# A change to a kernel

A Trainium2 kernel in raw Bass. Each change is traced through the code before it is run; then its result is given, and at the end why.

## The inputs

From the reference program:

~~~python
D_MODEL = 1024
BATCH = 1
SEQ = 256
DEPTH = 2
N_MIXERS = 2
N_LAYERS_A = (DEPTH + 1) // 2
N_LAYERS_B = DEPTH // 2
A_HEADS = 4
A_QK_DIM = D_MODEL // (2 * A_HEADS)
A_V_DIM = D_MODEL // A_HEADS
A_CHUNK = 128
A_HQ = A_HEADS * A_QK_DIM
A_HV = A_HEADS * A_V_DIM
A_IN_COLS = 2 * A_HQ + 2 * A_HV + 2 * A_HEADS
B_HEADS = 8
B_HEAD_DIM = D_MODEL // (2 * B_HEADS)
B_V_DIM = 2 * B_HEAD_DIM
B_ROT_DIM = B_HEAD_DIM // 4
ROPE_THETA = 500000.0
Q_BLOCK = 128
B_IN_COLS = 3 * D_MODEL
N_EXPERTS = 16
N_GROUPS = 4
EXPERTS_PER_GROUP = N_EXPERTS // N_GROUPS
TOP_K = 2
D_EXPERT = 512
MOE_BLOCK = 128
EPS = 1e-6
RW_HEADS = 8
RW_HEAD = 64
RW_DIM = RW_HEADS * RW_HEAD
RW_LORA_W = 64
RW_LORA_A = 64
RW_LORA_G = 128
RW_SPLITS = [RW_DIM, 2 * RW_DIM, 3 * RW_DIM, 3 * RW_DIM + RW_LORA_W,
             3 * RW_DIM + RW_LORA_W + RW_LORA_A]
SG_GROUPS = 4
SG_CHUNK = 128
SG_GROUP_DIM = 128
SG_DIM = SG_GROUPS * SG_GROUP_DIM
AB_IN_DIM = AB_SHIFT_DIM + 2 * SG_DIM
MLA_HEADS = 16
def setup_inputs(seed=0):
    out = dict(first_inputs(seed))
    for name, value in second_inputs(seed + 1).items():
        if name != "x":
            out[name + "_2"] = value
    return out
def setup_inputs(seed=0):
    import zlib
    import numpy as np
    out = dict(_drawn_inputs(seed))
    spreads = {}
    factors = {'a_h_norm': 3.146,
     'b_q_norm': 5.425,
     'b_k_norm': 7.773,
     'b_lam_k1': 2.699,
     'b_lam_k2': 3.351,
     'b_o_norm': 3.678,
     'rw_w2_2': 8.0,
     'rw_a0_2': 2.877,
     'rw_k_k_2': 8.0,
     'rw_k_a_2': 4.887,
     'rw_gn_g_2': 8.0,
     'rw_gn_b_2': 7.707,
     'sg_ln_g_2': 8.0,
     'sg_ln_b_2': 8.0,
     'sg_b_2': 2.749,
     'mla_q_norm_2': 8.0,
     'mla_kv_norm_2': 8.0,
     'moe_b_group_2': 8.0,
     'moe_b_expert_2': 8.0}
    for name, (base, spread) in spreads.items():
        noise = np.random.default_rng([zlib.crc32(name.encode()), seed]).standard_normal(out[name].shape)
        drawn = base * np.exp(spread * noise) if base else spread * noise
        out[name] = jnp.asarray(drawn.astype(out[name].dtype))
    for name, factor in factors.items():
        out[name] = (out[name] * factor).astype(out[name].dtype)
    return out
~~~

## The kernel

This version passes the check below. Parts that the changes do not touch are left out, as marked.

~~~python
from contextlib import ExitStack, contextmanager
import math
import numpy as np
import concourse.bass as bass
from concourse import mybir
F32 = mybir.dt.float32
I32 = mybir.dt.int32
ALU = mybir.AluOpType
ACT = mybir.ActivationFunctionType
AX_X = mybir.AxisListType.X
P = 128
D = 1024
KT = D // P
S = 256
# ... lines 15 to 29 left out
CAP = 64
MAXLEFT = 2 * S // CAP
def shape_constants():
# ... lines 33 to 40 left out
    c["iota"] = np.broadcast_to(np.arange(S)[None, :], (P, S))
# ... lines 42 to 115 left out
def linker(eng, sem):
    count = [0]
    def link(ins):
        count[0] += 1
        ins.then_inc(sem, 1)
        eng.wait_ge(sem, count[0])
    return link
def warm(C, func):
    return C.nc.scalar.activation(C.small[:, WARM_COL:WARM_COL + 1], C.small[:, ONE_COL:ONE_COL + 1], func)
class Chip:
    def __init__(self, nc, t, ctx, cnames):
# ... lines 127 to 132 left out
        self.big = sb("scratch", [P, NBUF * BUF])
        self.B = [self.big[:, i * BUF:(i + 1) * BUF] for i in range(NBUF)]
        self.PS = ctx.enter_context(nc.psum_tensor("PS", [P, 8, BANK], F32))
# ... lines 136 to 139 left out
        self.left = sb("left", [1, 20], I32)
# ... lines 141 to 188 left out
def project(C, tag, tiles, units, evict, on="act", nb=4, loads=(), late={}, late_evict=None,
# ... lines 190 to 196 left out
    with stage(nc, tag, "chain summed evicted late_evicted aside reply landed") as (
            block, chain, summed, evicted, late_evicted, aside, reply, landed):
# ... lines 199 to 245 left out
        if late or vector:
            @block.vector
            def _(dve):
                link = linker(dve, chain)
# ... lines 250 to 259 left out
def cm_tiles(C, u, x, cols=None, m=P, kt=KT, at=0):
# ... lines 261 to 264 left out
def tm_tiles(C, u, x, kt=KT, cols=slice(None)):
# ... lines 266 to 268 left out
def norm(C, tag, src, groups, per, mat, n, eps, sq, out, post=None, affine=None, center=None, floor=None,
# ... lines 270 to 279 left out
    with stage(nc, tag, "chain mean_sum centered squared square_sum logged root scaled landed") as (
            block, chain, mean_sum, centered, squared, square_sum, logged, root, scaled, landed):
# ... lines 282 to 290 left out
        def _(dve):
            link = linker(dve, chain)
# ... lines 293 to 360 left out
def modulated_norm(C, tag, gain, shift, scale, loads=()):
# ... lines 362 to 369 left out
def layer_norm(C, tag, src, g, b, loads=()):
# ... lines 371 to 387 left out
def ada_unit(C, pe, at, u, last_u=11):
# ... lines 389 to 400 left out
        last = C.nc.vector.tensor_scalar(acc, w[:, k, :], c, None, ALU.mult) if k == 0 else \
# ... lines 402 to 405 left out
def ada_finish(C, tag, l, units=0, first=0, n=12):
# ... lines 407 to 409 left out
    with stage(nc, tag, "chain summed taken turned") as (block, chain, summed, taken, turned):
# ... lines 411 to 415 left out
        def _(act):
            act.wait_ge(summed, 1)
            nc.scalar.copy(rows, C.PS[:, ADA_BANK, :]).then_inc(taken, 1)
        @block.tensor
        def _(pe):
# ... lines 421 to 424 left out
            pe.wait_ge(taken, 1)
# ... lines 426 to 429 left out
        def _(dve):
            link = linker(dve, chain)
# ... lines 432 to 434 left out
            link(nc.vector.tensor_reduce(m.rearrange("p (u j) -> p u j", j=4), got, AX_X, ALU.add))
# ... lines 436 to 445 left out
def attention(C, tag, items, scale, causal, maps, scores, values, combine, buf, mask):
# ... lines 447 to 449 left out
    W = maps * 2 * P
    E = [buf[:, i * W:(i + 1) * W].rearrange("p (m k) -> p m k", m=maps) for i in range(3)]
# ... lines 452 to 458 left out
    with stage(nc, tag, "chain scored limit expd probs transposed probs_T pv_done out") as (
            block, chain, scored, limit, expd, probs, transposed, probs_T, pv_done, out):
        @block.tensor
        def _(pe):
            for i in range(n + 3):
# ... lines 464 to 473 left out
                if 2 <= i < n + 2:
# ... lines 475 to 478 left out
                    for b in range(nks[j]):
                        last = nc.tensor.transpose(C.PS[:, 2 + j % 2, b * P:(b + 1) * P],
                                                   E[j % 3][:, 0, b * P:(b + 1) * P], C.ident[:, :])
# ... lines 482 to 495 left out
        def _(dve):
            link = linker(dve, chain)
            for i in range(n + 1):
                if i < n:
# ... lines 500 to 506 left out
                    link(nc.vector.tensor_reduce(mx[i % 3], bank(i, 0, nk * P), AX_X, ALU.max))
                    nc.vector.tensor_scalar(mx[i % 3], mx[i % 3], -scale, None, ALU.mult).then_inc(limit, 1)
                if i >= 1:
                    j = i - 1
                    e, s = E[j % 3], sm[j % 3]
# ... lines 512 to 521 left out
        def _(act):
            warm(C, ACT.Exp)
            for i in range(n + 3):
                if i < n:
# ... lines 526 to 528 left out
                    for m in range(maps):
                        last = nc.scalar.activation(E[i % 3][:, m, 0:nks[i] * P], C.PS[:, 6 * (i % 2) + m, 0:nks[i] * P],
# ... lines 531 to 558 left out
def mlstm(C):
# ... lines 560 to 607 left out
    with stage(nc, "ml_gate", "chain abs_z log1p u_ready u_T") as (block, chain, abs_z, log1p, u_ready, u_T):
        @block.vector
        def _(dve):
            link = linker(dve, chain)
# ... lines 612 to 648 left out
    with stage(nc, "ml_mix", "chain bcast clamped expd scored weighted summed taken") as (
            block, chain, bcast, clamped, expd, scored, weighted, summed, taken):
# ... lines 651 to 654 left out
        def _(pe):
            def start(h):
                if h >= 2:
                    pe.wait_ge(taken, h - 1)
# ... lines 659 to 665 left out
            for h in range(4):
# ... lines 667 to 671 left out
                if h:
                    pe.wait_ge(taken, h)
# ... lines 674 to 682 left out
        def _(dve):
            link = linker(dve, chain)
# ... lines 685 to 691 left out
            for h in range(4):
# ... lines 693 to 709 left out
                dve.sem_inc(taken, 1)
# ... lines 711 to 731 left out
def diff_attention(C):
# ... lines 733 to 751 left out
    c2 = float(np.float32(np.round((2 * math.pi - c1) * 2 ** 21) / 2 ** 21))
    c3 = float(np.float32(2 * math.pi - c1 - c2))
    half = float(np.nextafter(np.float32(math.pi), np.float32(0)))
    def tables(dve, link, evicted, aside, reply):
# ... lines 756 to 764 left out
        for i in range(2):
            a, b = lamr[:, 128 * i:128 * i + 64], lamr[:, 128 * i + 64:128 * i + 128]
            link(nc.vector.tensor_tensor(a, a, b, ALU.mult))
            link(nc.vector.tensor_reduce(lam[:, i:i + 1], a, AX_X, ALU.add))
# ... lines 769 to 789 left out
def norm_rope(C, tag, parts, rot, cos, sin):
# ... lines 791 to 798 left out
    with stage(nc, tag, "chain squared square_sum logged root normed scaled turned roped") as (
            block, chain, squared, square_sum, logged, root, normed, scaled, turned, roped):
# ... lines 801 to 832 left out
        def _(dve):
            link = linker(dve, chain)
# ... lines 835 to 889 left out
                               wkv[:, k, g * 1024:(g + 1) * 1024].rearrange("p (h c) -> p h c", c=P)[:, :, 64:128])
                              for k in range(2)], P, 512))
    kind = [i for i in range(len(tiles)) if i not in late]
    def evict(act, i, ps):
        i = kind.index(i)
        if i < 16:
            return nc.scalar.copy(QS[i // 8][0:96, i % 8, :], ps)
        if i < 32:
            return nc.scalar.copy(KS[(i - 16) // 8][0:64, i % 8, :], ps)
        g, tt = divmod(i - 32, 2)
        return nc.scalar.copy(V[:, tt, g * 512:(g + 1) * 512], ps)
    r = slice(64, 96)
    T = tiles3(C.B[7])
    order = sorted(late)
    def late_evict(link, i, ps):
        j = order.index(i) - 1
        if j < 0:
            link(nc.vector.tensor_tensor(T[r, 0, :], ps[r, :], sin[r, :], ALU.mult))
            link(nc.vector.tensor_tensor(kpe[r, :], kpe[r, :], cos[r, :], ALU.mult))
            link(nc.vector.tensor_tensor(kpe[r, :], kpe[r, :], T[r, 0, :], ALU.add))
            for g in range(2):
                last = nc.vector.tensor_copy(KS[g][r, :, :], kpe[r, :].unsqueeze(1).to_broadcast([32, 8, S]))
            return last
        x = QS[j // 4][r, 2 * (j % 4):2 * (j % 4) + 2, :]
        tmp = T[r, 2 * (j % 4):2 * (j % 4) + 2, :]
        wide = lambda y: y[r, :].unsqueeze(1).to_broadcast([32, 2, S])
        link(nc.vector.tensor_tensor(tmp, ps[r, :].rearrange("p (h t) -> p h t", t=S), wide(sin), ALU.mult))
        link(nc.vector.tensor_tensor(x, x, wide(cos), ALU.mult))
        return nc.vector.tensor_tensor(x, x, tmp, ALU.add)
    project(C, "mla_qkv", tiles, 2, evict, nb=8, late=late, late_evict=late_evict)
    attention(C, "mla_att", [(h, qb) for h in range(16) for qb in range(TT)], 96 ** -0.5, True, 1,
              lambda h, mm, qb, nk: [(QS[h // 8][0:96, h % 8, qb * P:(qb + 1) * P], KS[h // 8][0:96, h % 8, 0:nk * P])],
              lambda h, kb: [(V[:, kb, h * 64:(h + 1) * 64], 64, 0)],
              (lambda h, qb: O[64 * (h % 2):64 * (h % 2) + 64, h // 2:h // 2 + 1, qb * P:(qb + 1) * P], None),
              C.big[:, 7 * BUF:9 * BUF], mask)
    T = tiles3(C.B[0])
    project(C, "mla_out", cm_tiles(C, 0, O) + cm_tiles(C, 1, O), 2, add_alpha(C, T), on="dve")
    return T
def cross_attention_loads(C):
    return [(tiles3(C.B[5]), C.t["mem_T"])]
def cross_attention(C, tag):
    nc = C.nc
    M = tiles3(C.B[5])
    Q, K_ = tiles3(C.B[1]), tiles3(C.B[2])
    V = C.B[3].rearrange("p (t v) -> p t v", t=TT)
    O = tiles3(C.B[4])
    tiles = cm_tiles(C, 0, C.X) + cm_tiles(C, 1, C.X) + cm_tiles(C, 2, M) + cm_tiles(C, 3, M) \
        + tm_tiles(C, 4, M) + tm_tiles(C, 5, M)
    def evict(act, i, ps):
        if i < 8:
            return nc.scalar.copy(Q[:, i, :], ps)
        if i < 16:
            return nc.scalar.copy(K_[:, i - 8, :], ps)
        a, tt = divmod(i - 16, 2)
        return nc.scalar.copy(V[:, tt, a * 512:(a + 1) * 512], ps)
    project(C, tag + "in", tiles, 6, evict)
    attention(C, tag + "att", [(h, qb) for h in range(4) for qb in range(TT)], 256 ** -0.5, False, 1,
              lambda h, mm, qb, nk: [(Q[:, 2 * h + k, qb * P:(qb + 1) * P], K_[:, 2 * h + k, :]) for k in range(2)],
              lambda h, kb: [(V[:, kb, h * 256 + x * P:h * 256 + (x + 1) * P], P, x) for x in range(2)],
              (lambda h, qb: O[:, 2 * h:2 * h + 2, qb * P:(qb + 1) * P], None), C.big[:, 5 * BUF:7 * BUF], None)
    T = tiles3(C.B[0])
    project(C, tag + "out", cm_tiles(C, 0, O) + cm_tiles(C, 1, O), 2, add_alpha(C, T), on="dve")
    return T
class Moe:
    def __init__(self, C, E):
        self.E, self.cap = E, CAP
        self.htok = C.B[6].rearrange("p (t d) -> p t d", t=TT)
        self.yacc = tiles3(C.B[7])
        b = C.big[:, 8 * BUF:10 * BUF]
        self.xg = b[:, 0:1024].rearrange("p (k c) -> p k c", k=KT)
        self.yg = b[:, 1024:2048]
        self.gT = b[:, 2048:2048 + S]
        self.gT_next = b[:, 3840:3840 + S]
        self.pick = b[:, 2304:2560].rearrange("p (t c) -> p t c", t=TT)
        self.sil = b[:, 2560:3072]
        self.actT = b[:, 3072:3584].rearrange("p (f c) -> p f c", f=4)
        self.pick_w = b[:, 3584:3840].rearrange("p (t c) -> p t c", t=TT)
        self.act = C.act_rows[:, :]
        w = E + 2
        self.rank = C.route[:, 0:2 * w].rearrange("p (t e) -> p t e", t=TT)
# ... lines 970 to 975 stand in the diff
def pick_first(nc, link, v, iota1, hot, tmp, mx, shape):
    link(nc.vector.tensor_reduce(mx, v, AX_X, ALU.max))
    link(nc.vector.tensor_tensor(tmp, v, mx.unsqueeze(2).to_broadcast(shape), ALU.is_equal))
    link(nc.vector.scalar_tensor_tensor(tmp, tmp, -1000.0, iota1.unsqueeze(1).to_broadcast(shape), ALU.mult, ALU.add))
    link(nc.vector.tensor_reduce(mx, tmp, AX_X, ALU.min))
    link(nc.vector.tensor_tensor(hot, tmp, mx.unsqueeze(2).to_broadcast(shape), ALU.is_equal))
def route_loads(C, M, w_router, rows, NL):
    b = C.B[4]
    wr = b[:, 0:KT * NL].rearrange("p (k n) -> p k n", k=KT)
    return [(wr[:, :, a:a + w.shape[1]], w.rearrange("(k p) n -> p k n", p=P)) for a, w in w_router] \
        + rows(b[:, 288:288 + NL]) + [(b[:, 384:384 + P], C.const("key_lt")), (M.iota, C.const("iota"))]
def moe1_loads(C):
    return route_loads(C, Moe(C, 16), [(0, C.t["w_router"])], lambda br: [(br, C.row("router_bias"))], 16)
def moe2_loads(C, l):
    t = C.t
    return route_loads(C, Moe(C, 32), [(0, t["moe_w_group_2"][l]), (4, t["moe_w_expert_2"][l])],
                       lambda br: [(br[:, 0:4], C.row("moe_b_group_2", 4 * l, 4)),
                                   (br[:, 4:36], C.row("moe_b_expert_2", 32 * l, 32))], 36)
def route(C, tag, M, X, hier):
    nc = C.nc
    E, G = M.E, 4
    per = E // G
    NL = E + G if hier else E
    b = C.B[4]
    wr = b[:, 0:KT * NL].rearrange("p (k n) -> p k n", k=KT)
    br = b[:, 288:288 + NL]
    lt = b[:, 384:384 + P]
    o = [512]
    def take(n, w=None):
        at = o[0]
        o[0] += TT * n
        return b[:, at:at + TT * n].rearrange("p (t n) -> p t n", t=TT)
    lg, sc = take(NL), take(NL)
    tmp, h1, h2, mk, sel, gs = take(E), take(E), take(E), take(E), take(E), take(E)
    pair = take(24)
    gtmp, ghot = take(G), take(G)
    mx, s1, s2, s3 = (take(1).rearrange("p t n -> p (t n)") for _ in range(4))
    cnt = take(E)
    iota1 = C.small[:, 32:32 + E]
    ghot_in = b[:, 1900:1912]
    sh, gsh = [P, TT, E], [P, TT, G]
    with stage(nc, tag, "chain logits sig chosen ranks ex") as (block, chain, logits, sig, chosen, ranks, ex):
        @block.tensor
        def _(pe):
            for tt in range(TT):
                for k in range(KT):
                    last = nc.tensor.matmul(C.PS[:, tt, 0:NL], X[:, k, tt * P:(tt + 1) * P], wr[:, k, :],
                                            start=(k == 0), stop=(k == KT - 1))
            last.then_inc(logits, 1)
            for tt in range(TT):
                for k in range(KT):
                    last = nc.tensor.transpose(C.PS[:, 4 + 2 * tt + k // 4, (k % 4) * P:(k % 4 + 1) * P],
                                               X[:, k, tt * P:(tt + 1) * P], C.ident[:, :])
            last.then_inc(logits, 1)
            pe.wait_ge(chosen, 1)
            nc.tensor.matmul(C.PS[:, 2, 0:E], lt, sel[:, 0, :], start=True, stop=True)
            nc.tensor.matmul(C.PS[:, 2, 64:64 + E], lt, sel[:, 1, :], start=True, stop=False)
            nc.tensor.matmul(C.PS[:, 2, 64:64 + E], C.ones[:, :], sel[:, 0, :], start=False, stop=True)
            for tt in range(TT):
                last = nc.tensor.matmul(C.PS[:, 3, 0:E], C.ones[:, :], sel[:, tt, :], start=(tt == 0), stop=(tt == 1))
            last.then_inc(ranks, 1)
        @block.scalar
        def _(act):
            act.wait_ge(logits, 1)
            lps = C.PS[:, 0:2, 0:NL]
            if hier:
                nc.scalar.copy(lg, lps).then_inc(sig, 1)
            else:
                nc.scalar.activation(lg, lps, ACT.Sigmoid).then_inc(sig, 1)
            act.wait_ge(logits, 2)
            for tt in range(TT):
                nc.scalar.copy(M.htok[:, tt, :], C.PS[:, 4 + 2 * tt:6 + 2 * tt, :].rearrange("p b n -> p (b n)"))
            if hier:
                act.wait_ge(ex, 1)
                nc.scalar.activation(ghot_in[:, 0:10], ghot_in[:, 0:10], ACT.Exp).then_inc(sig, 1)
        @block.vector
        def _(dve):
            link = linker(dve, chain)
            dve.wait_ge(sig, 1)
            link(nc.vector.tensor_scalar(iota1, M.iota[:, 0:E], 1001.0, None, ALU.add))
            link(nc.vector.tensor_tensor(sc, lg, br.unsqueeze(1).to_broadcast([P, TT, NL]), ALU.add))
            if hier:
                gsc, esc = sc[:, :, 0:G], sc[:, :, G:NL]
            else:
                esc = sc
                gsc = gtmp
                v = sc.rearrange("p t (g e) -> p (t g) e", e=per)
                pv = pair.rearrange("p t n -> p (t n)")[:, 0:48].rearrange("p (g n) -> p g n", n=6)
                TG = TT * G
                link(nc.vector.tensor_tensor(pv[:, :, 0:3], v[:, :, 1:4], v[:, :, 0:1].to_broadcast([P, TG, 3]), ALU.add))
                link(nc.vector.tensor_tensor(pv[:, :, 3:5], v[:, :, 2:4], v[:, :, 1:2].to_broadcast([P, TG, 2]), ALU.add))
                link(nc.vector.tensor_tensor(pv[:, :, 5:6], v[:, :, 3:4], v[:, :, 2:3], ALU.add))
                link(nc.vector.tensor_reduce(gsc.rearrange("p t g -> p (t g)"), pv, AX_X, ALU.max))
            gt = gs[:, :, 0:G]
            if hier:
                link(nc.vector.tensor_reduce(s3, gsc, AX_X, ALU.max))
                gin = ghot_in[:, 0:8].rearrange("p (t g) -> p t g", t=TT)
                link(nc.vector.tensor_tensor(gin, gsc, s3.unsqueeze(2).to_broadcast(gsh), ALU.subtract))
            pick_first(nc, link, gsc, iota1[:, 0:G], ghot, gt, mx, gsh)
            link(nc.vector.tensor_scalar(gt, ghot, 1.0, -NEG, ALU.subtract, ALU.mult))
            for tt in range(TT):
                g3 = lambda x: x[:, tt, :].rearrange("p (g e) -> p g e", e=per)
                link(nc.vector.tensor_tensor(g3(mk), g3(esc), ghot[:, tt, :].unsqueeze(2).to_broadcast([P, G, per]), ALU.mult))
                link(nc.vector.tensor_tensor(g3(mk), g3(mk), gt[:, tt, :].unsqueeze(2).to_broadcast([P, G, per]), ALU.add))
            if hier:
                link(nc.vector.tensor_reduce(s1, mk, AX_X, ALU.max))
            pick_first(nc, link, mk, iota1, h1, tmp, mx, sh)
            link(nc.vector.scalar_tensor_tensor(mk, h1, 2 * NEG, mk, ALU.mult, ALU.add))
            if hier:
                link(nc.vector.tensor_reduce(s2, mk, AX_X, ALU.max))
                link(nc.vector.tensor_tensor(ghot_in[:, 8:10], s2, s1, ALU.subtract))
                dve.sem_inc(ex, 1)
            pick_first(nc, link, mk, iota1, h2, tmp, mx, sh)
            link(nc.vector.tensor_tensor(sel, h1, h2, ALU.add))
            dve.sem_inc(chosen, 1)
            link(nc.vector.memset(M.gate[:, :, E:E + 2], 0.0))
            link(nc.vector.memset(M.rank[:, :, E:E + 2], -1.0))
            gate = M.gate[:, :, 0:E]
            if hier:
                dve.wait_ge(sig, 2)
                e2 = ghot_in[:, 8:10]
                link(nc.vector.tensor_reduce(s1, ghot_in[:, 0:8].rearrange("p (t g) -> p t g", t=TT), AX_X, ALU.add))
                link(nc.vector.tensor_scalar(s2, e2, 1.0, None, ALU.add))
                link(nc.vector.tensor_tensor(s1, s1, s2, ALU.mult))
                link(nc.vector.reciprocal(s1, s1))
                link(nc.vector.tensor_tensor(s2, s1, e2, ALU.mult))
                link(nc.vector.tensor_tensor(gate, h1, s1.unsqueeze(2).to_broadcast(sh), ALU.mult))
                link(nc.vector.tensor_tensor(tmp, h2, s2.unsqueeze(2).to_broadcast(sh), ALU.mult))
                link(nc.vector.tensor_tensor(gate, gate, tmp, ALU.add))
            else:
                link(nc.vector.tensor_tensor(tmp, lg, sel, ALU.mult))
                link(nc.vector.tensor_reduce(s1, tmp, AX_X, ALU.add))
                link(nc.vector.reciprocal(s1, s1))
                link(nc.vector.tensor_tensor(gate, tmp, s1.unsqueeze(2).to_broadcast(sh), ALU.mult))
            dve.wait_ge(ranks, 1)
            rank = M.rank[:, :, 0:E]
# ... lines 1112 to 1138 stand in the diff
            col = bass.ds(e + x, 1)
            c = slice(64 * x, 64 * x + 64)
            nc.vector.tensor_scalar(M.pick[:, tt, c], M.iota[:, 0:64], M.rank[:, tt, col], None, ALU.is_equal)
            last = nc.vector.tensor_scalar(M.pick_w[:, tt, c], M.iota[:, 0:64], M.rank[:, tt, col], M.gate[:, tt, col],
                                           ALU.is_equal, ALU.mult)
    last.then_inc(done, 1)
def gather(C, M, w, done):
    nc = C.nc
    for k in range(KT):
        for tt in range(TT):
            nc.tensor.matmul(C.PS[:, k // 4, (k % 4) * P:(k % 4) * P + w], M.htok[:, tt, k * P:(k + 1) * P],
                             M.pick[:, tt, 0:w], start=(tt == 0), stop=(tt == 1))
    for tt in range(TT):
        last = nc.tensor.transpose(C.PS[0:w, 3, tt * P:(tt + 1) * P], M.pick_w[:, tt, 0:w], C.ident[:, :])
    last.then_inc(done, 1)
def take_gathered(C, M, w, done):
    nc = C.nc
    for g in range(2):
        nc.scalar.copy(M.xg[:, 4 * g:4 * g + 4, 0:w], C.PS[:, g, :].rearrange("p (k c) -> p k c", c=P)[:, :, 0:w])
    nc.scalar.copy(M.gT_next[0:w, :], C.PS[0:w, 3, 0:S]).then_inc(done, 1)
def row_product(C, x, ws, bank, col=slice(None)):
    nc = C.nc
    n = x.shape[1]
    for k in range(n):
        for i, w in enumerate(ws):
            last = nc.tensor.matmul(C.PS[64 * i:64 * i + 64, bank, :], x[:, k, 64 * i:64 * i + 64], w[:, k, col],
                                    start=(k == 0), stop=(k == n - 1))
    return last
def turn_act(C, M, w, bank):
    nc = C.nc
    for f in range(4):
        last = nc.tensor.transpose(C.PS[:, bank, f * P:f * P + w], M.act[0:w, f * P:(f + 1) * P], C.ident[0:w, 0:w])
    return last
def scatter_quarter(C, M, q, w, bank, gT):
    nc = C.nc
    for j in range(2):
        d = 2 * q + j
        last = nc.tensor.matmul(C.PS[:, bank, j * S:(j + 1) * S], M.yg[0:w, d * P:(d + 1) * P], gT[0:w, :],
                                start=True, stop=True)
    return last
def accumulate(C, M, q, bank, done):
    nc = C.nc
    y = M.yacc[:, 2 * q:2 * q + 2, :].rearrange("p j t -> p (j t)")
    nc.vector.tensor_tensor(y, y, C.PS[:, bank, :], ALU.add).then_inc(done, 1)
def experts(C, tag, M, sources):
    nc = C.nc
# ... lines 1185 to 1193 stand in the diff
                for j in range(6):
                    v = u0 + RING + j
                    src = sources[j // 2](2 * i + (2 + j % 2))
                    sp.wait_ge(C.slot_free[v % RING], i + v // RING)
                    sp.dma_start(C.unit(v), src).then_inc(C.slot_loaded[v % RING], 16)
            C.refill(sp, u0 + 6 * (pairs - 1), 6)
        @block.tensor
        def _(pe):
            def arrived(i, j):
                for u in (u0 + j, u0 + j + 1):
                    pe.wait_ge(C.slot_loaded[u % RING], i * 16 + 16 * (u // RING + 1))
            def scatter(p):
                pe.wait_ge(y_taken, 2 * p + 2)
                pe.wait_ge(added, 4 * p + 1)
                for q in range(4):
                    if q == 3:
                        pe.wait_ge(added, 4 * p + 2)
                    scatter_quarter(C, M, q, P, SB[q], M.gT).then_inc(scattered, 1)
            pe.wait_ge(picked, 1)
            gather(C, M, P, gathered)
            with pe.Fori(0, pairs) as p:
                pe.wait_ge(taken, p + 1)
                arrived(p, 0)
                row_product(C, M.xg, [C.unit(u0), C.unit(u0 + 1)], 2).then_inc(gate_done, 1)
                arrived(p, 2)
                row_product(C, M.xg, [C.unit(u0 + 2), C.unit(u0 + 3)], 3).then_inc(up_done, 1)
                scatter(p)
                pe.wait_ge(act_ready, p + 1)
                turn_act(C, M, P, 4).then_inc(act_turned, 1)
                pe.wait_ge(picked, p + 2)
                gather(C, M, P, gathered)
                pe.wait_ge(actT_ready, p + 1)
                pe.wait_ge(added, 4 * p + 4)
                arrived(p, 4)
                for half in range(2):
                    row_product(C, M.actT, [C.unit(u0 + 4), C.unit(u0 + 5)], 5 + half,
                                slice(half * 512, (half + 1) * 512)).then_inc(down_done, 1)
            scatter(pairs)
        @block.scalar
        def _(act):
            act.wait_ge(gathered, 1)
            take_gathered(C, M, P, taken)
            with act.Fori(0, pairs) as p:
                act.wait_ge(gate_done, p + 1)
                for j in range(2):
                    act.sem_inc(C.freed(u0 + j), 1)
                nc.scalar.activation(M.sil, C.PS[:, 2, :], ACT.Silu).then_inc(silu_done, 1)
                act.wait_ge(act_turned, p + 1)
                nc.scalar.copy(M.actT, C.PS[:, 4, :].rearrange("p (f c) -> p f c", c=P)).then_inc(actT_ready, 1)
                act.wait_ge(gathered, p + 2)
                nc.scalar.copy(M.gT, M.gT_next).then_inc(gT_moved, 1)
                act.wait_ge(gT_moved, p + 1)
                take_gathered(C, M, P, taken)
                for half in range(2):
                    act.wait_ge(down_done, 2 * p + (half + 1))
                    if half:
                        for j in range(4, 6):
                            act.sem_inc(C.freed(u0 + j), 1)
# ... lines 1252 to 1261 stand in the diff
                dve.wait_ge(silu_done, p + 1)
                dve.wait_ge(up_done, p + 1)
                for j in range(2, 4):
                    dve.sem_inc(C.freed(u0 + j), 1)
                nc.vector.tensor_tensor(M.act, M.sil, C.PS[:, 3, :], ALU.mult).then_inc(act_ready, 1)
                for q in range(4):
                    dve.wait_ge(scattered, 4 * p + (q + 1))
                    accumulate(C, M, q, SB[q], added)
            for q in range(4):
                dve.wait_ge(scattered, 4 * pairs + q + 1)
                accumulate(C, M, q, SB[q], added)
    C.used += 6 * pairs
def experts_left(C, tag, M, sources):
    nc = C.nc
    names = "gate_in up_in down_in picked gathered taken gate_done silu_done act_ready act_turned actT_ready down_done y_taken scattered added"
    with stage(nc, tag, names) as (block, gate_in, up_in, down_in, picked, gathered, taken, gate_done, silu_done, act_ready, act_turned,
                                   actT_ready, down_done, y_taken, scattered, added):
        def blocks(eng, body):
            count = eng.value_load(M.left[0:1, 0:1], min_val=0, max_val=MAXLEFT)
            with eng.If(count > 0):
                with eng.Fori(0, count) as n:
                    body(n)
        def entry(eng, at, n, top):
            return eng.value_load(M.left[0:1, bass.ds(n + at, 1)], min_val=0, max_val=top)
        @block.sync
        def _(sp):
            def body(n):
                e = entry(sp, 1, n, M.E - 1)
                srcs = [s(e) for s in sources]
                sp.wait_ge(down_done, n + 1)
                for dst, src, loaded in zip(M.ow, srcs, (gate_in, up_in, down_in)):
                    sp.dma_start(dst, src).then_inc(loaded, 16)
            blocks(sp, body)
        @block.tensor
        def _(pe):
            pe.sem_inc(down_done, 1)
            def body(n):
                pe.wait_ge(added, n + 1)
                pe.wait_ge(picked, n + 1)
                gather(C, M, 64, gathered)
                pe.wait_ge(taken, n + 1)
                pe.wait_ge(gate_in, n * 16 + 16)
                row_product(C, M.xg, [M.ow[0]], 2)
                pe.wait_ge(up_in, n * 16 + 16)
                row_product(C, M.xg, [M.ow[1]], 3).then_inc(gate_done, 1)
                pe.wait_ge(act_ready, n + 1)
                turn_act(C, M, P, 4).then_inc(act_turned, 1)
                pe.wait_ge(actT_ready, n + 1)
                pe.wait_ge(down_in, n * 16 + 16)
                row_product(C, M.actT, [M.ow[2]], 5, slice(0, 512))
                row_product(C, M.actT, [M.ow[2]], 6, slice(512, 1024)).then_inc(down_done, 1)
                pe.wait_ge(y_taken, n + 1)
                for q in range(4):
                    last = scatter_quarter(C, M, q, 64, q, M.gT_next)
                last.then_inc(scattered, 1)
            blocks(pe, body)
        @block.scalar
        def _(act):
            def body(n):
                act.wait_ge(gathered, n + 1)
                take_gathered(C, M, 64, taken)
                act.wait_ge(gate_done, n + 1)
                nc.scalar.activation(M.sil[0:64, :], C.PS[0:64, 2, :], ACT.Silu).then_inc(silu_done, 1)
                act.wait_ge(act_turned, n + 1)
                nc.scalar.copy(M.actT[:, :, 0:64],
                               C.PS[:, 4, :].rearrange("p (f c) -> p f c", c=P)[:, :, 0:64]).then_inc(actT_ready, 1)
                act.wait_ge(down_done, n + 2)
                nc.scalar.copy(M.yg[0:64, :], C.PS[0:64, 5:7, :].rearrange("p b n -> p (b n)")).then_inc(y_taken, 1)
            blocks(act, body)
        @block.vector
        def _(dve):
            dve.sem_inc(added, 1)
            def body(n):
                e, first = entry(dve, 1, n, M.E - 1), entry(dve, 9, n, S - 64)
                for tt in range(TT):
                    col = bass.ds(e, 1)
                    want = M.iota[:, bass.ds(first, 64)]
                    nc.vector.tensor_scalar(M.pick[:, tt, 0:64], want, M.rank[:, tt, col], None, ALU.is_equal)
                    last = nc.vector.tensor_scalar(M.pick_w[:, tt, 0:64], want, M.rank[:, tt, col], M.gate[:, tt, col],
                                                   ALU.is_equal, ALU.mult)
                last.then_inc(picked, 1)
                dve.wait_ge(silu_done, n + 1)
                nc.vector.tensor_tensor(M.act[0:64, :], M.sil[0:64, :], C.PS[0:64, 3, :], ALU.mult).then_inc(act_ready, 1)
                dve.wait_ge(scattered, n + 1)
                y = M.yacc.rearrange("p j t -> p (j t)")
                nc.vector.tensor_tensor(y, y, C.PS[:, 0:4, :].rearrange("p b n -> p (b n)"), ALU.add).then_inc(added, 1)
# ... lines 1348 to 1350 left out
    M = Moe(C, 16)
# ... lines 1352 to 1366 left out
    M = Moe(C, 32)
# ... lines 1368 to 1390 left out
def mixer_ab(C):
    nc, t = C.nc, C.t
    B = C.B
# ... lines 1394 to 1430 left out
    def gate_norm(dve, link, evicted, aside, reply):
        dve.wait_ge(evicted, 6)
        nc.vector.tensor_tensor(ws, ws, le.unsqueeze(1).to_broadcast([P, 4, P]), ALU.mult)
        link(nc.vector.tensor_reduce(mean, z, AX_X, ALU.add))
# ... lines 1435 to 1437 left out
        link(nc.vector.tensor_reduce(var, q3, AX_X, ALU.add))
# ... lines 1439 to 1467 left out
    A, G = half(B[3], 0), half(B[3], 1)
# ... lines 1469 to 1479 left out
    K2, E = half(B[6], 0), half(B[6], 1)
# ... lines 1481 to 1485 left out
    def decays(dve, link, evicted, aside, reply):
        for j in range(4):
            nc.vector.tensor_scalar(KK[:, j, :], k[:, j, :], C.v("rw_k_k_2", j), None, ALU.mult)
        link(nc.vector.memset(E, 1.0))
        link(nc.vector.memset(flat(E).rearrange("p (n c) -> p n c", c=RC)[:, :, 0:1], 0.0))
        dve.wait_ge(evicted, 4)
        link(nc.vector.tensor_scalar(LW, LW, -math.exp(-0.5), None, ALU.mult))
        link(nc.vector.tensor_tensor_scan(flat(CS), flat(E), flat(LW), 0.0, ALU.mult, ALU.add))
# ... lines 1494 to 1499 left out
        for j in range(4):
            nc.vector.scalar_tensor_tensor(E[:, j, :], r[:, j, :], C.v("rw_r_k_2", j), K2[:, j, :], ALU.mult, ALU.mult)
# ... lines 1502 to 1507 left out
    with stage(nc, "rw_scale", "chain expd used bonus") as (block, chain, expd, used, bonus):
        @block.tensor
        def _(pe):
            for j in range(4):
                last = nc.tensor.matmul(C.PS[:, j // 2, (j % 2) * S:(j % 2 + 1) * S], C.ones64[:, :], E[:, j, :],
# ... lines 1513 to 1520 left out
        def _(dve):
            link = linker(dve, chain)
# ... lines 1523 to 1561 left out
    for tb in range(TT):
# ... lines 1563 to 1573 left out
        with stage(nc, f"rw_mat{tb}", "chain product masked turned a_taken") as (block, chain, product, masked, turned, a_taken):
# ... lines 1575 to 1591 left out
            def _(dve):
                link = linker(dve, chain)
# ... lines 1594 to 1615 left out
        with stage(nc, f"rw_inv{tb}", "chain squared grown taken applied solved gturned") as (
                block, chain, squared, grown, taken, applied, solved, gturned):
            @block.tensor
            def _(pe):
                for n in range(3):
                    if n:
                        pe.wait_ge(taken, 2 * n)
# ... lines 1623 to 1627 left out
                    pe.wait_ge(taken, 2 * n + 2)
# ... lines 1629 to 1643 left out
            def _(act):
                for n in range(3):
# ... lines 1646 to 1648 left out
                    nc.scalar.copy(UM, bank8(0)).then_inc(taken, 1)
                    if n < 2:
                        nc.scalar.copy(UT, bank8(2)).then_inc(taken, 1)
                    else:
                        act.sem_inc(taken, 1)
# ... lines 1654 to 1656 left out
            def _(dve):
                link = linker(dve, chain)
# ... lines 1659 to 1682 left out
    with stage(nc, "rw_seq", "chain state read sa update shown intra") as (block, chain, state, read, sa, update, shown, intra):
# ... lines 1684 to 1713 left out
        def _(dve):
            link = linker(dve, chain)
# ... lines 1716 to 1779 left out
        C = Chip(nc, t, ctx, cnames)
        C.plan = weight_plan(t)
# ... lines 1782 to 1868 left out
~~~

## The check

Each version is built for the chip and then run in the instruction-level simulator with its race detector on. The run must end, and the outputs must be finite and agree with the reference within bounds. A version can fail by a data race, a semaphore race, a deadlock, NaN or inf, wrong values, a read of memory that it has not written, or a refusal by the build. The simulator fills memory that was never written with NaN and refuses most reads of bytes that still belong to an earlier tile.

## Change 1, to the kernel above

~~~diff
--- before.py
+++ after.py
@@ -970,6 +970,7 @@
         self.gate = C.route[:, 2 * w:4 * w].rearrange("p (t e) -> p t e", t=TT)
         self.iota = C.route[:, 136:136 + S]
         self.left = C.left
+        self.count = C.B[1][0:1, 544:544 + E]
         self.ow = (C.big[:, 0:4096].rearrange("p (k n) -> p k n", k=KT),
                    C.big[:, 4096:8192].rearrange("p (k n) -> p k n", k=KT),
                    C.big[:, 8192:12288].rearrange("p (k n) -> p k n", k=4))
@@ -1112,27 +1113,30 @@
             link(nc.vector.scalar_tensor_tensor(tmp, C.PS[:, 2, 0:128].rearrange("p (t n) -> p t n", t=TT)[:, :, 0:E], 1.0,
                                                 sel, ALU.add, ALU.mult))
             link(nc.vector.tensor_scalar(rank, tmp, -1.0, None, ALU.add))
-            n = 3 * E
-            o1 = lambda i: C.B[1][0:1, i * 96:i * 96 + n]
-            live, before, key, hit, one = o1(0), o1(1), o1(2), o1(3), o1(4)
-            r3 = lambda x: x.rearrange("p (b e) -> p b e", b=3)
-            for i in range(3):
-                link(nc.vector.tensor_scalar(live[:, i * E:(i + 1) * E], C.PS[0:1, 3, 0:E], float((i + 1) * M.cap), None,
-                                             ALU.is_gt))
-                link(nc.vector.tensor_copy(r3(key)[:, i, :], M.iota[0:1, 0:E]))
-            link(nc.vector.memset(one, 1.0))
-            link(nc.vector.tensor_tensor_scan(before, one, live, 0.0, ALU.mult, ALU.add))
-            link(nc.vector.tensor_copy(M.left[:, 0:1], before[:, n - 1:n]))
-            link(nc.vector.tensor_tensor(before, before, live, ALU.mult))
-            lst = C.B[1][0:1, 512:512 + 16]
-            for j in range(MAXLEFT):
-                link(nc.vector.tensor_scalar(hit, before, float(j + 1), None, ALU.is_equal))
-                link(nc.vector.tensor_tensor(one, hit, key, ALU.mult))
-                link(nc.vector.tensor_reduce(lst[:, j:j + 1], one, AX_X, ALU.add))
-                for i in range(3):
-                    link(nc.vector.tensor_scalar(r3(one)[:, i, :], r3(hit)[:, i, :], float((i + 1) * M.cap), None, ALU.mult))
-                link(nc.vector.tensor_reduce(lst[:, 8 + j:9 + j], one, AX_X, ALU.add))
-            link(nc.vector.tensor_copy(M.left[:, 1:17], lst))
+            nc.vector.tensor_copy(M.count, C.PS[0:1, 3, 0:E])
+def list_left(C, M, link):
+    nc, E = C.nc, M.E
+    n = 3 * E
+    o1 = lambda i: C.B[1][0:1, i * 96:i * 96 + n]
+    live, before, key, hit, one = (o1(i) for i in range(5))
+    r3 = lambda x: x.rearrange("p (b e) -> p b e", b=3)
+    for i in range(3):
+        nc.vector.tensor_scalar(live[:, i * E:(i + 1) * E], M.count, float((i + 1) * M.cap), None, ALU.is_gt)
+        nc.vector.tensor_copy(r3(key)[:, i, :], M.iota[0:1, 0:E])
+    link(nc.vector.memset(one, 1.0))
+    link(nc.vector.tensor_tensor_scan(before, one, live, 0.0, ALU.mult, ALU.add))
+    nc.vector.tensor_copy(M.left[:, 0:1], before[:, n - 1:n])
+    link(nc.vector.tensor_tensor(before, before, live, ALU.mult))
+    lst = C.B[1][0:1, 512:512 + 16]
+    for j in range(MAXLEFT):
+        link(nc.vector.tensor_scalar(hit, before, float(j + 1), None, ALU.is_equal))
+        link(nc.vector.tensor_tensor(one, hit, key, ALU.mult))
+        link(nc.vector.tensor_reduce(lst[:, j:j + 1], one, AX_X, ALU.add))
+        for i in range(3):
+            last = nc.vector.tensor_scalar(r3(one)[:, i, :], r3(hit)[:, i, :], float((i + 1) * M.cap), None, ALU.mult)
+        link(last)
+        link(nc.vector.tensor_reduce(lst[:, 8 + j:9 + j], one, AX_X, ALU.add))
+    link(nc.vector.tensor_copy(M.left[:, 1:17], lst))
 def build_pick(nc, M, e, done):
     for tt in range(TT):
         for x in range(2):
@@ -1185,9 +1189,9 @@
     E, u0 = M.E, C.used
     pairs = E // 2
     SB = (7, 5, 6, 7)
-    names = "picked gathered taken gate_done up_done silu_done act_ready act_turned actT_ready down_done y_taken scattered added gT_moved"
+    names = "picked gathered taken gate_done up_done silu_done act_ready act_turned actT_ready down_done y_taken scattered added gT_moved chain"
     with stage(nc, tag, names) as (block, picked, gathered, taken, gate_done, up_done, silu_done, act_ready, act_turned,
-                                   actT_ready, down_done, y_taken, scattered, added, gT_moved):
+                                   actT_ready, down_done, y_taken, scattered, added, gT_moved, chain):
         @block.sync
         def _(sp):
             with sp.Fori(0, pairs - 1) as i:
@@ -1252,10 +1256,11 @@
                     nc.scalar.copy(M.yg[:, half * 512:(half + 1) * 512], C.PS[:, 5 + half, :]).then_inc(y_taken, 1)
         @block.vector
         def _(dve):
+            build_pick(nc, M, 0, picked)
             nc.vector.memset(M.gT, 0.0).then_inc(y_taken, 1)
             nc.vector.memset(M.yg, 0.0).then_inc(y_taken, 1)
             nc.vector.memset(M.yacc, 0.0).then_inc(added, 1)
-            build_pick(nc, M, 0, picked)
+            list_left(C, M, linker(dve, chain))
             with dve.Fori(0, pairs) as p:
                 dve.wait_ge(gathered, p + 1)
                 build_pick(nc, M, 2 * p + 2, picked)
~~~

### Trace

1. Hunks in order.
- Moe: adds `self.count = C.B[1][0:1, 544:544 + E]`, a view on partition 0.
- route: the tail on `M.left` is removed. One `nc.vector.tensor_copy(M.count, C.PS[0:1, 3, 0:E])`, not linked, replaces it.
- `list_left`: the same arithmetic reads `M.count` instead of PSUM bank 3. Some instructions lose their `link`.
- experts names: `chain` is added to both the string and the tuple.
- experts vector block: `build_pick(nc, M, 0, picked)` goes first, then three memsets, then `list_left`, then the Fori.

2. Does the new view collide inside B[1]? With E = 32, n = 96. The five rows occupy 0:96, 96:192, 192:288, 288:384 and 384:480. `lst` is 512:528 and `M.count` is 544:576. With E = 16, n = 48 and count is 544:560. The ranges are disjoint.

3. Does anything in experts use B[1]? `htok` is B[6], `yacc` is B[7], and `xg`, `yg`, `gT`, `pick`, `sil`, `actT`, `pick_w` and `gT_next` lie in columns 8*BUF to 10*BUF. `M.ow` covers big columns 0:12288, which reach B[1], but only `experts_left` loads them, one stage later. `C.unit(...)` lies in lines left out. Nothing printed overlaps.

4. Is `M.count` written before it is read? The copy runs after `dve.wait_ge(ranks, 1)`, and `ranks` rises on the last bank 3 matmul. VectorE reading PSUM and writing fp32 SBUF is legal. The copy carries no increment and is the last vector instruction of the stage. The ACT block ends the non-hier route with `nc.scalar.copy(M.htok[:, tt, :], ...)`, also without an increment, and experts' PE reads `htok` in `gather`. The body of `stage` is left out. The printed hand-over of `htok` needs the stage end to order completed work, and `count` depends on the same boundary.

5. Does moving the list into experts create a PSUM conflict? `gather` writes banks 0, 1 and 3 once `picked` is 1, while `list_left` runs. `list_left` has no PSUM operand, because `live` now comes from `M.count` in SBUF. The memsets are SBUF only. No bank is shared.

6. Semaphore counts after the reorder. `build_pick` gives picked = 1, the memsets give y_taken = 2 and added = 1. PE at p = 0 needs picked 1, later y_taken 2, added 1, then picked 2. At p = 1 `scatter` needs y_taken 4, added 5, then 6 for q = 3. After the last trip `scatter(pairs)` needs y_taken 2*pairs+2 and added 4*pairs+1, then 4*pairs+2. None of these totals changed. DVE reaches its Fori after finite self-waits on `chain`, which nobody else increments. No cycle arises.

7. Chain counting: `linker(dve, chain)` starts at 0 in a stage that now opens its own `chain`. The calls are straight-line Python outside the Fori, so the values climb 1, 2, 3 and so on. After `memset(one)` and the scan come the product, then four per j for 8 trips, then the final copy. The experts name list now has 15 entries in string and tuple, as many as `experts_left`.

8. RAW inside `list_left`. `live` and `key` are six unlinked writes to distinct slices, followed by `link(nc.vector.memset(one, 1.0))`. The Trainium skill's PSUM page states that the VectorE queue is strict FIFO, and `build_pick` signals its two outputs by the last instruction only. The wait on the memset therefore covers `live` before the scan and `key` before `one = hit * key`.

9. The j loop. Trip 0: `hit` linked, `one` linked, reduce into lst[0] linked, then three scalings of disjoint thirds of `one`. They read `hit`, and only the third is linked. The reduce into lst[8] follows. Trip 1 rewrites `hit` after those links. Trip 7 writes lst[7] and lst[15], and the copy to `M.left[:, 1:17]` comes after the linked reduce. The loop holds.

10. The remaining unlinked line is `nc.vector.tensor_copy(M.left[:, 0:1], before[:, n - 1:n])`. The very next instruction is `link(nc.vector.tensor_tensor(before, before, live, ALU.mult))`. The copy reads column n-1 of `before` (column 95 of 96 for E = 32, column 47 of 48 for E = 16), and the product writes that same column. Is there a wait between them? The last one belongs to the scan, before the copy. The product's own wait comes after it. In the old code the copy was linked, so the read had completed before the overwrite.

11. Does queue order close that write-after-read? FIFO issue is not completion. The VectorE page says that its drain does not make a same-engine read-after-write safe, and says nothing that promises a write-after-read. It does say that a next op starts earlier when not held; these two operands start at partition 0 like their predecessors, so nothing visible holds the product. In practice the one-element read likely comes first, so values would stay right, but a detector that counts completions sees an open pair.

12. How does the kernel treat the same shape elsewhere? In the ACT loop `nc.scalar.copy(M.gT, M.gT_next).then_inc(gT_moved, 1)` is followed by `act.wait_ge(gT_moved, p + 1)`, then `take_gathered` overwrites `gT_next`. No other engine waits on `gT_moved`, and PE reaches `gT` through `y_taken`. That semaphore orders only a read before an overwrite on one engine. It indicates that such a pair needs a wait in the detector, although it may be caution.

13. Consumers of `M.left`: `experts_left` loads it on every engine through `value_load`, one stage after experts. Slot 0 is covered by later chain waits, and slots 1:17 by the final link. The values equal the old ones.

14. Weighing. Sizes, counts, the PSUM hand-off and the values all hold. The one access without a closing line is the read of `before[:, n - 1:n]` against the in-place product behind it. If the detector asks for completion between same-engine accesses, it stops there at the first experts stage. If it accepts queue order for a read before a write, the version passes. The `gT_moved` wait tips the forecast slightly towards a reported data race.

Verdict before the run: it fails with a data race (chance of passing: 48 in 100).

### Result

The version failed with a data race.

~~~text
RaceCondition: Single-core race (core 0)
WRITE(scratch) without proper synchronization with prior op READ(scratch) which is DVE instruction #226, but this WRITE is only synchronized with DVE instructions through #225.
Prior Instruction I-1994 : DVE TensorCopy wait:S[moe1_0e_chain]>=2 out=[dt.int32@left_set:[[20, 1], [1, 1]]] in=[dt.float32@scratch_set+2191:[[20480, 1], [1, 1]]] 
Current Instruction I-1995 : DVE TensorTensor out=[dt.float32@scratch_set+2144:[[20480, 1], [1, 48]]] in=[dt.float32@scratch_set+2144:[[20480, 1], [1, 48]], dt.float32@scratch_set+2048:[[20480, 1], [1, 48]]] op=AluOpType.mult  update:S[moe1_0e_chain]++1
~~~

## Trying a fix

Steps 10 and 11 found it. Instruction #226 is the unlinked `tensor_copy` reading `before[:, n - 1:n]` at scratch+2191; I-1995 overwrites 2144 to 2191, synchronized only through #225, the scan. The copy must complete before the product, so its `link` has to return; no other printed pair lacks one.

~~~diff
--- before.py
+++ after.py
@@ -1126,5 +1126,5 @@
     link(nc.vector.memset(one, 1.0))
     link(nc.vector.tensor_tensor_scan(before, one, live, 0.0, ALU.mult, ALU.add))
-    nc.vector.tensor_copy(M.left[:, 0:1], before[:, n - 1:n])
+    link(nc.vector.tensor_copy(M.left[:, 0:1], before[:, n - 1:n]))
     link(nc.vector.tensor_tensor(before, before, live, ALU.mult))
     lst = C.B[1][0:1, 512:512 + 16]
~~~

The linked copy raises `chain` to 3 and VectorE waits for it before the product, so the read is complete. Later chain values all rise by one in the linker itself, and no other engine uses `chain`. The other unlinked writes touch disjoint slices and are covered by a later link. What remains is a fault hidden behind this one, such as the unlinked `M.count` copy at the stage end or an unseen user of B[1]. Chance of passing: 91 in 100.

The patched version passed the check.

The run confirms that the one restored `link` removes the report and that no later fault appears in the check; the patched version was not run on a chip. The patch cures the fault. It gives up only the freedom to issue the product before the copy completes; the change's other thinned links and the move into `experts` stay. That no other printed pair lacks a link rests, for `M.count`, on the left-out `stage`.

## Why change 1 failed

For two VectorE instructions such as these, the detector asks that the write come behind a wait or an explicit drain that covers the earlier read of the same bytes; that it asks for such order even on one engine comes from the message. Before the change, the copy's own `link` supplied that wait.

Whether a chip would be harmed is not settled. The Trainium skill's PSUM page calls the VectorE queue strict FIFO, and its VectorE page warns about same-engine read-after-write, a different hazard. Harm looks unlikely, since the one-element read is issued first.

The trace in hindsight. The forecast was right, by the right cause. Step 10 decided it, and step 12 supported it with the wait on `gT_moved`, as an inference about the checker.

Step 7 is false in "four per j for 8 trips": each j links `hit`, the product into `one`, the first reduce, `last` and the second reduce, which is five. Step 9 lists them correctly. Step 13 is false in "on every engine": the `blocks` calls are on sync, tensor, scalar and vector, not GpSimd.

The result settles the doubt of steps 11 and 14: queue order does not satisfy the detector for this pair. Steps 3 and 4 rested on `C.unit` and `stage`, whose bodies are left out. The patched version keeps both arrangements, and the check accepts them.

To carry over. When `link` calls are thinned out in a raw Bass chain, check for each unlinked instruction what it reads as well as what it writes, and whether a wait or an explicit drain covers it before the next write to the bytes that it read and before the next access to the bytes that it wrote, on the same engine too.
